# A change to a kernel

A Trainium2 kernel in Tile. Each change is traced through the code before it is run; then its result is given, and at the end why.

## The inputs

From the reference program:

~~~python
D_MODEL = 1024
BATCH = 1
SEQ = 2048
DEPTH = 1
N_META = 16
SWA_HEADS = 8
SWA_KV_HEADS = 2
SWA_HEAD_DIM = 64
SWA_WIDTH = SWA_HEADS * SWA_HEAD_DIM
SWA_KV_WIDTH = SWA_KV_HEADS * SWA_HEAD_DIM
WINDOW = 128
GLA_HEADS = 4
GLA_WIDTH = D_MODEL - SWA_WIDTH
GLA_V_DIM = GLA_WIDTH // GLA_HEADS
GLA_K_DIM = GLA_V_DIM // 2
GLA_K_WIDTH = GLA_HEADS * GLA_K_DIM
GLA_GATE_RANK = 16
GLA_TAU = 16.0
GLA_CHUNK = 64
D_FF = ((8 * D_MODEL + 3 * 256 - 1) // (3 * 256)) * 256
LN_EPS = 1e-5
RMS_EPS = 1e-6
ALPHA = (2.0 * DEPTH) ** 0.25
BETA = (8.0 * DEPTH) ** -0.25
IN_SPLITS = (SWA_WIDTH, SWA_KV_WIDTH, SWA_KV_WIDTH,
             GLA_K_WIDTH, GLA_K_WIDTH, GLA_WIDTH,
             GLA_WIDTH, GLA_GATE_RANK)
D_IN = int(sum(IN_SPLITS))
NEG_INF = -1e30
kernel_name = "hymba_gla_swa_sink_alibi_deepnorm"
_drawn_inputs = setup_inputs
def setup_inputs(seed: int = 0) -> dict:
    key = jax.random.key(seed)
    ks = jax.random.split(key, 20)
    f32 = jnp.float32
    nrm = lambda k, shape, s: jax.random.normal(k, shape, dtype=f32) * s
    col_scale = np.ones((D_IN,), dtype=np.float32)
    off = np.concatenate([[0], np.cumsum(IN_SPLITS)])
    col_scale[off[2]:off[3]] = BETA
    col_scale[off[5]:off[6]] = BETA
    return {
        "x": nrm(ks[0], (BATCH, SEQ, D_MODEL), 1.0),
        "meta_tokens": nrm(ks[1], (N_META, D_MODEL), 1.0),
        "ln_in_g": 1.0 + nrm(ks[2], (D_MODEL,), 0.02),
        "ln_in_b": nrm(ks[3], (D_MODEL,), 0.02),
        "w_in": nrm(ks[4], (DEPTH, D_MODEL, D_IN), D_MODEL ** -0.5) * jnp.asarray(col_scale),
        "b_in": nrm(ks[5], (DEPTH, D_IN), 0.02),
        "w_gate_lr2": nrm(ks[6], (DEPTH, GLA_GATE_RANK, GLA_K_WIDTH), GLA_GATE_RANK ** -0.5),
        "b_gate_lr2": nrm(ks[7], (DEPTH, GLA_K_WIDTH), 0.1),
        "attn_sinks": nrm(ks[8], (DEPTH, SWA_HEADS), 0.5),
        "gla_norm_g": 1.0 + nrm(ks[9], (DEPTH, GLA_V_DIM), 0.02),
        "w_out": nrm(ks[10], (DEPTH, D_MODEL, D_MODEL), BETA * D_MODEL ** -0.5),
        "ln1_g": 1.0 + nrm(ks[11], (DEPTH, D_MODEL), 0.02),
        "ln1_b": nrm(ks[12], (DEPTH, D_MODEL), 0.02),
        "w_ffn_gate": nrm(ks[13], (DEPTH, D_MODEL, D_FF), D_MODEL ** -0.5),
        "w_ffn_up": nrm(ks[14], (DEPTH, D_MODEL, D_FF), D_MODEL ** -0.5),
        "w_ffn_down": nrm(ks[15], (DEPTH, D_FF, D_MODEL), BETA * D_FF ** -0.5),
        "ln2_g": 1.0 + nrm(ks[16], (DEPTH, D_MODEL), 0.02),
        "ln2_b": nrm(ks[17], (DEPTH, D_MODEL), 0.02),
    }
def setup_inputs(seed=0):
    import zlib
    import numpy as np
    out = dict(_drawn_inputs(seed))
    spreads = {}
    factors = {'meta_tokens': 3.889,
     'b_in': 4.463,
     'b_gate_lr2': 5.816,
     'attn_sinks': 8.0,
     'gla_norm_g': 8.0,
     'ln1_g': 2.723,
     'ln1_b': 2.767,
     'ln2_g': 2.86,
     'ln2_b': 2.874}
    for name, (base, spread) in spreads.items():
        noise = np.random.default_rng([zlib.crc32(name.encode()), seed]).standard_normal(out[name].shape)
        drawn = base * np.exp(spread * noise) if base else spread * noise
        out[name] = __import__('jax').numpy.asarray(drawn.astype(out[name].dtype))
    for name, factor in factors.items():
        out[name] = (out[name] * factor).astype(out[name].dtype)
    return out
~~~

## The kernel

This version passes the check below. Parts that the changes do not touch are left out, as marked.

~~~python
from contextlib import ExitStack
import numpy as np
import concourse.bass as bass
import concourse.tile as tile
from concourse import mybir
F32 = mybir.dt.float32
F32R = mybir.dt.float32r
U8 = mybir.dt.uint8
AF = mybir.ActivationFunctionType
ALU = mybir.AluOpType
P = 128
D = 1024
KT = D // P
NM = 16
DFF = 2816
NF = DFF // P
NP = NF // 2
TB = 512
NB = TB // P
EPS_LN = 1e-5
EPS_RMS = 1e-6
ALPHA = 2.0 ** 0.25
SLOPES = [2.0 ** -(h + 1) for h in range(8)]
LEVELS = [64, 32, 16, 8, 4, 2]
UNITS = ["k_s", "v_s", "q_s0", "q_s1", "q_s2", "q_s3", "q_g0", "q_g1", "k_g0", "k_g1", "r0", "r1", "r2", "r3"]
def constants():
# ... lines 27 to 38 left out
    c["c_dist"] = np.concatenate(
        [meta, first, meta - P, comb, meta - 2 * P, comb, meta - 3 * P, comb, meta - 4 * P, comb], axis=1).astype(np.float32)
    lv = np.zeros((P, len(LEVELS) + 1, 64), np.float32)
    for n, s in enumerate(LEVELS + [1]):
        q = i.reshape(-1, 2, s)[:, 1, :].reshape(-1)
# ... lines 44 to 48 left out
    c["c_slope"] = np.concatenate(
        [np.tile(-pair.reshape(1, 8), (P, 1)), np.tile((1.0 / pair).reshape(1, 8), (P, 1)),
         np.repeat(0.125 / pair, 64, axis=1).T], axis=1).astype(np.float32)
    rep = np.tile(np.eye(NM, dtype=np.float32), (1, 8))
# ... lines 53 to 58 left out
def host_layout(inp):
    f = lambda n: np.asarray(inp[n])
    a = {}
    a["x"] = f("x")[0]
# ... lines 63 to 78 left out
    a["w2"] = f("w_gate_lr2")[0]
    a["b2"] = f("b_gate_lr2")[0].reshape(1, 256)
    s = f("attn_sinks")[0]
    a["sinks"] = np.stack([s[:4], s[4:]], 1).reshape(1, 8)
# ... lines 83 to 85 left out
    a["w_o"] = wo[rows].reshape(2, 4, P, 4, 256).transpose(3, 0, 2, 1, 4)
    gu = np.stack([f(n)[0].reshape(2, KT // 2, P, NP, 2, P) for n in ("w_ffn_gate", "w_ffn_up")])
    a["w_gu"] = gu.transpose(4, 5, 1, 3, 0, 2, 6).reshape(NP, 2, 2, P, D)
    a["w_d"] = f("w_ffn_down")[0].reshape(NP, 2, P, 2, 512).transpose(1, 3, 2, 0, 4)
    a["ln1_gt"] = f("ln1_g")[0].reshape(KT, P).T
    a["ln1_bt"] = f("ln1_b")[0].reshape(KT, P).T
    return {k: np.ascontiguousarray(v) for k, v in a.items()}
def body(ctx, tc, t, seq):
    nc = tc.nc
    NSB = seq // TB
    PSUM = bass.MemoryType.PSUM
    r32 = lambda ap: ap.bitcast(F32)
    cp = ctx.enter_context(tc.tile_pool(name="cp", bufs=1))
    dr = ctx.enter_context(tc.tile_pool(name="dr", bufs=1, space=bass.MemoryType.DRAM))
    h_sc = dr.tile([seq, D], F32, name="h_sc")
    n_sc = dr.tile([seq, D], F32, name="n_sc")
    n_scT = [dr.tile([P, KT, TB], F32, name=f"n_scT{s}") for s in range(NSB)]
    TF = min(1024, seq)
    HT = TF // 2
    NTB = seq // TF
    NT = HT // P
    t_sc = [dr.tile([2, P, KT // 2, 2, HT], F32, name=f"t_sc{n}") for n in range(NTB)]
    a_sc = [dr.tile([7, P, NP, HT], F32, name=f"a_sc{n}") for n in range(seq // TF)]
    gqk_sc = dr.tile([NSB * NB, P, 4, P], F32, name="gqk_sc")
    hT_sc = dr.tile([NSB, P, KT, TB], F32, name="hT_sc")
    mS_sc = dr.tile([NSB, P, 4, TB], F32, name="mS_sc")
    def const(name, shape, src, dt=F32):
        c = cp.tile(shape, dt, name=name)
        nc.sync.dma_start(c, src)
        return c
    ident = const("ident", [P, P], t["c_ident"])
    neghalf = cp.tile([P, 4], F32, name="neghalf")
    nc.vector.memset(neghalf, -0.5)
    half = cp.tile([P, 1], F32, name="half")
    nc.vector.memset(half, 0.5)
    warm = cp.tile([P, 1], F32, name="warm")
    nc.scalar.activation(warm, half, AF.Copy)
    def normalise(sm, xt, n, name):
        st = sm(f"st_{name}", [P, 2, 6])
        for c in range(2):
            nc.vector.bn_stats(st[:n, c, :], xt[:n, c * 512 : (c + 1) * 512])
        mv = sm(f"mv_{name}", [P, 2])
        nc.vector.bn_aggr(mv[:n], st[:n].rearrange("p a b -> p (a b)"))
        v = sm(f"lv_{name}", [P, 1])
        nc.vector.tensor_scalar(v[:n], mv[:n, 1:2], EPS_LN, None, op0=ALU.add)
        r = sm(f"lr_{name}", [P, 1])
        nc.gpsimd.tensor_tensor(r[:n], v[:n], neghalf[:n, 0:1], op=ALU.pow)
        m = sm(f"lm_{name}", [P, 1])
        nc.vector.tensor_scalar(m[:n], mv[:n, 0:1], r[:n, 0:1], -1.0, op0=ALU.mult, op1=ALU.mult)
        nc.scalar.activation(xt[:n], xt[:n], AF.Identity, bias=m[:n, 0:1], scale=r[:n, 0:1])
    def affine(xt, g, b, n):
        nc.vector.tensor_tensor(xt[:n], xt[:n], g[:n], op=ALU.mult)
        nc.gpsimd.tensor_tensor(xt[:n], xt[:n], b[:n], op=ALU.add)
    def split_into(hi, lo, src, lo_eng=None):
        nc.scalar.activation(hi, src, AF.Copy)
        (lo_eng or nc.vector).tensor_tensor(lo, src, r32(hi), op=ALU.subtract)
    hm_raw = cp.tile([P, KT, NM], F32, name="hm_raw")
    hm = cp.tile([P, 2, KT, NM], F32R, name="hm")
    def matmuls(out, terms):
        n = len(terms)
        for i, (l, r) in enumerate(terms):
            nc.tensor.matmul(out, l, r, start=(i == 0), stop=(i == n - 1))
    rows = [slice(0, 64), slice(64, 128)]
    kTm = cp.tile([P, 2, NM], F32, name="kTm")
    wpool = ctx.enter_context(tc.tile_pool(name="wpool", bufs=1))
    def staging(name):
        return wpool.tile([P, D], F32, tag="x", name=name, bufs=3)
    def load_split(src, name, lo_eng=None):
        st = staging(f"st_{name}")
        nc.sync.dma_start(st, src)
        hl = wpool.tile([P, 2, D], F32R, tag="whl", name=f"hl_{name}", bufs=4)
        split_into(hl[:, 0, :], hl[:, 1, :], st, lo_eng or nc.gpsimd)
        return hl
    def unit(src, name, c=P, lo_eng=None):
        return load_split(src.rearrange("p k c -> p (k c)"), name, lo_eng).rearrange("p a (k c) -> p a k c", c=c)
    c3 = ctx.enter_context(ExitStack())
    gp = c3.enter_context(tc.tile_pool(name="gp", bufs=1))
    def gla_constants():
        def gconst(name, shape, src, dt=F32):
            c = gp.tile(shape, dt, name=name)
            nc.sync.dma_start(c, src)
            return c
        bu = gconst("gbu", [P, 14], t["b_u"])
# ... lines 169 to 172 left out
        def mask(name, src):
            n = src.shape[1]
            f = staging(f"f_{name}")
            nc.sync.dma_start(f[:, :n], src)
            m = gp.tile([P, n], U8, name=name)
            nc.vector.tensor_copy(m, f[:, :n])
            return m
        eye = mask("eye", t["c_eye"])
        lev = mask("lev", t["c_lev"]).rearrange("p (l q) -> p l q", q=64)
        w2 = gp.tile([48, 256], F32, name="w2s")
        nc.vector.memset(w2, 0.0)
        nc.sync.dma_start(w2[0:16, :], t["w2"])
        nc.sync.dma_start(w2[16:17, :], t["b2"])
        nc.sync.dma_start(w2[32:48, :], t["w2"])
        blr = gp.tile([48, 1], F32, name="blr")
# ... lines 188 to 190 left out
        brh = gp.tile([P, 4], F32, name="brh")
        nc.vector.tensor_scalar(brh, bu[:, 10:14], 0.5, None, op0=ALU.mult)
        brg = gp.tile([P, 4], F32, name="brg")
        nc.vector.tensor_scalar(brg, bu[:, 10:14], gng[:, 0:1], None, op0=ALU.mult)
        wlr = staging("wlr")[:, : KT * 16].rearrange("p (k c) -> p k c", c=16)
        nc.sync.dma_start(wlr, t["w_lr"])
        wlr2 = gp.tile([P, KT, 48], F32R, name="wlr2")
# ... lines 198 to 200 left out
    with ExitStack() as c1:
        hps = [c1.enter_context(tc.tile_pool(name=f"hp{i}", bufs=1)) for i in range(2)]
        mp = c1.enter_context(tc.tile_pool(name="mp", bufs=1))
        wp = c1.enter_context(tc.tile_pool(name="wp", bufs=1))
        psm = c1.enter_context(tc.tile_pool(name="psm", bufs=1, space=PSUM))
        ps = c1.enter_context(tc.tile_pool(name="ps", bufs=1, space=PSUM))
        def load_x(r):
            xt = wp.tile([P, D], F32, tag="xl", name=f"x_{r}", bufs=3)
            nc.sync.dma_start(xt, t["x"][r : r + P, :])
            return xt
        def mconst(name, shape, src, dt=F32):
            c = mp.tile(shape, dt, name=name)
            nc.sync.dma_start(c, src)
            return c
        first = [load_x(0)]
        lng = mconst("lng", [P, D], t["ln_in_g"].partition_broadcast(P))
        first.append(load_x(P))
        lnb = mconst("lnb", [P, D], t["ln_in_b"].partition_broadcast(P))
        first.append(load_x(2 * P))
        first.append(wp.tile([P, D], F32, tag="pr", name="x_last", bufs=2))
        nc.sync.dma_start(first[3], t["x"][3 * P : 4 * P, :])
# ... lines 222 to 230 left out
        sel = mp.tile([P, P], U8, name="sel")
        nc.vector.tensor_copy(sel, self_)
        sinkd = mp.tile([P, 8], F32, name="sinkd")
        nc.vector.tensor_tensor(sinkd, sink, islope, op=ALU.mult)
        bq = mp.tile([P, 4], F32, name="bq")
        nc.vector.tensor_tensor(bq, bu[:, 2:6], qsc, op=ALU.mult)
        khh = mp.tile([P, 2, 704], F32R, name="khh")
        kll = mp.tile([P, 2, 704], F32R, name="kll")
        vn = mp.tile([P, NB + 1, P], F32, name="vn")
        vbd = mp.tile([P, NB, P], F32, name="vbd")
# ... lines 241 to 243 left out
        def t2k(name):
            return wp.tile([P, 512], F32, tag="t2k", name=name, bufs=3)
        def small(name, shape):
            return wp.tile(shape, F32, tag="small", name=name, bufs=12)
        def lsmall(name, shape):
            return wp.tile(shape, F32, tag="lsmall", name=name, bufs=10)
        def mm_psum(name):
            return psm.tile([P, 512], F32, tag="mm", name=name, bufs=2)
        def t_psum(name):
            return ps.tile([P, 4, P], F32, tag="T", name=name, bufs=2)
        def s_psum(name):
            return ps.tile([P, 512], F32, tag="S", name=name, bufs=2)
        def acc_psum(name):
            return ps.tile([P, 512], F32, tag="acc", name=name, bufs=1)
        def load_meta():
            xm = wp.tile([P, D], F32, tag="xl", name="xm", bufs=3)
            nc.sync.dma_start(xm[:NM], t["meta"])
            normalise(lsmall, xm, NM, "meta")
            affine(xm, lng, lnb, NM)
            tp = t_psum("tpm")
            for k in range(KT):
                nc.tensor.transpose(tp[:, k // 4, (k % 4) * NM : (k % 4 + 1) * NM], xm[:NM, k * P : (k + 1) * P], ident[:NM, :NM])
            nc.vector.tensor_copy(hm_raw.rearrange("p (a k) m -> p a (k m)", a=2), tp[:, 0:2, 0 : 4 * NM])
            split_into(hm[:, 0], hm[:, 1], hm_raw)
        def hidden(s):
            h = hps[s % 2].tile([P, 2, KT, TB], F32R, tag="h", name=f"h{s}", bufs=1)
            return h[:, 0], h[:, 1]
        def load_tokens(s, h, ns):
            th, tl = h
            for n in ns:
# ... lines 274 to 281 left out
                for g in range(2):
# ... lines 283 to 286 left out
                    else:
                        tp = ps.tile([P, 4, P], F32, tag="L", name=f"tp{r}_{g}", bufs=1)
# ... lines 289 to 291 left out
                    raw = wp.tile([P, 512], F32, tag="hr", name=f"hr{r}_{g}", bufs=2).rearrange("p (k q) -> p k q", q=P)
# ... lines 293 to 298 left out
        def project(u, s, h, want_meta=False):
            w = unit(t["w_u"][u], f"u{u}_{s}", lo_eng=nc.vector if s == 0 and u < 3 else None)
            terms = lambda a, b: [m for k in range(KT) for m in ((w[:, 0, k, :], a(k)), (w[:, 0, k, :], b(k)), (w[:, 1, k, :], a(k)))]
            pt = mm_psum(f"pu{u}_{s}")
            matmuls(pt, terms(lambda k: h[0][:, k, :], lambda k: h[1][:, k, :]))
            if not want_meta:
                return pt
            pm = acc_psum(f"pm{u}")[:, :NM]
            matmuls(pm, terms(lambda k: hm[:, 0, k, :], lambda k: hm[:, 1, k, :]))
            return pt, pm
        blk = lambda ap: ap.rearrange("p (n q) -> p n q", q=144)
        def k_write(pt, b, n, w, c0, c1_, name):
            raw = t2k(f"kr{name}")[:, : pt.shape[1]]
            nc.scalar.activation(raw, pt, AF.Identity, bias=b)
            v = lambda ap: ap.rearrange("p (n q) -> p n q", q=w).to_broadcast((64, n, w)) if ap.shape[1] == w else ap.rearrange("p (n q) -> p n q", q=w)
            for kv in range(2):
                p = rows[kv]
                for o in rows:
                    nc.scalar.activation(blk(khh[o, kv, P:704])[:, :, c0:c1_], v(raw[p]), AF.Copy)
                for o in rows:
                    nc.gpsimd.tensor_tensor(blk(kll[o, kv, P:704])[:, :, c0:c1_], v(raw[p]),
                                            r32(blk(khh[p, kv, P:704])[:, :, c0:c1_]), op=ALU.subtract)
        def swa_kv(s, h):
# ... lines 322 to 339 left out
            if s == 0:
# ... lines 341 to 344 left out
                vmn = mp.tile([NM, P], F32, name="vmn")
# ... lines 346 to 351 left out
        def swa_q(s, c, h):
            pt = project(2 + c, s, h)
            raw = t2k(f"qraw{s}_{c}")
            b, sc = bq[:, c : c + 1], qsc[:, c : c + 1]
            qs = wp.tile([P, 2, TB], F32R, tag="qs", name=f"qs{s}_{c}", bufs=2)
            nc.scalar.activation(raw, pt, AF.Identity, bias=b, scale=sc)
            for hh in range(2):
                p = rows[hh]
                nc.scalar.activation(qs[p, hh, :], pt[p], AF.Identity, bias=b[p], scale=sc[p])
                nc.gpsimd.tensor_tensor(qs[rows[1 - hh], hh, :], raw[p], r32(qs[p, hh, :]), op=ALU.subtract)
            return qs
        def swa_heads(s, c, qs):
            pr = wp.tile([P, NB, 2, 144], F32, tag="pr", name=f"pr{s}_{c}", bufs=2)
# ... lines 365 to 395 left out
            pmn = wp.tile([P, P], F32, tag="ptm", name=f"pmn{s}_{c}", bufs=2)
            nc.vector.tensor_copy(pmn.rearrange("p (a b m) -> p a b m", a=NB, b=2), pr[:, :, :, 0:NM])
            nc.tensor.transpose(tm[:, 0, :], pmn, ident)
            pm = wp.tile([P, P], F32, tag="ptm", name=f"ptm{s}_{c}", bufs=2)
            nc.scalar.activation(pm, tm[:, 0, :], AF.Copy)
            oa = acc_psum(f"oa{s}_{c}")
            for n2 in range(NB // 2):
# ... lines 403 to 405 left out
                pf = wp.tile([P, 4, P], F32, tag="ptf", name=f"pf{s}_{c}_{n2}", bufs=2)
                pc = wp.tile([P, 4, P], F32, tag="ptc", name=f"pc{s}_{c}_{n2}", bufs=2)
                pp = wp.tile([P, 4, P], F32, tag="ptp", name=f"pp{s}_{c}_{n2}", bufs=2)
# ... lines 409 to 418 left out
            on = wp.tile([P, 512], F32, tag="on", name=f"on{s}_{c}", bufs=2)
# ... lines 420 to 425 left out
            mr = wp.tile([P, 512], F32, tag="on", name=f"ms{s}_{c}", bufs=2)
            nc.scalar.activation(mr, to.rearrange("p n q -> p (n q)"), AF.Copy)
            (nc.scalar if s == NSB - 1 else nc.sync).dma_start(mS_sc[s, :, c, :], mr)
        def gla_qk(s, c, h):
            u = 6 + c
            pt = project(u, s, h, s == 0 and c >= 2)
            if s == 0 and c >= 2:
                pt, pm = pt
                nc.scalar.activation(kTm[:, c - 2, :], pm, AF.Identity, bias=bu[:, u : u + 1])
            raw = wp.tile([P, 512], F32, tag="gr", name=f"gr{s}_{c}", bufs=2)
            nc.scalar.activation(raw, pt, AF.Identity, bias=bu[:, u : u + 1])
            (nc.scalar if s == NSB - 1 else nc.sync).dma_start(gqk_sc[s * NB : (s + 1) * NB, :, c, :].rearrange("n p q -> p n q"), raw.rearrange("p (n q) -> p n q", q=P))
# ... lines 438 to 441 left out
        qs = swa_q(0, 0, hs)
# ... lines 443 to 460 left out
    EARLY = ["b11", "t2", "t1", "b21"]
    hops = ctx.enter_context(ExitStack())
    hops1 = ctx.enter_context(ExitStack())
    pools = {}
    def quarter(tb, kh, th, k, n):
        c = tb * TF + th * HT
        k0 = kh * (KT // 2) + k
        return n_scT[c // TB][:, k0 : k0 + n, c % TB : c % TB + HT]
    def combine(tb, k, tile_):
        def load(kh, th):
            x = tile_(f"cb{tb}_{k}_{kh}{th}")
            nc.sync.dma_start(x, quarter(tb, kh, th, k, 1)[:, 0, :])
            return x
        def op(f, o, x, y, how):
            i, j = COMBINED[f]
            nc.vector.tensor_tensor(o, x, y, op=how)
            nc.sync.dma_start(t_sc[tb][i, :, k, j], o)
# ... lines 478 to 483 left out
    SOURCE = {"b11": (0, 0), "b21": (1, 0), "b22": (1, 1)}
    COMBINED = {"t2": (0, 0), "t1": (0, 1), "t4": (1, 0), "t3": (1, 1)}
    def make(f, tb):
        pool = pools["hop1" if f in EARLY else "hop2"]
        x = pool.tile([P, 2, KT // 2, HT], F32R, tag=f"h_{f}", name=f"h_{f}_{tb}", bufs=1)
        for k in range(KT // 2):
            raw = pools["hop1"].tile([P, HT], F32, tag="mk", name=f"r_{f}{tb}_{k}", bufs=3)
            if f in SOURCE:
                nc.sync.dma_start(raw, quarter(tb, *SOURCE[f], k, 1)[:, 0, :])
            else:
                i, j = COMBINED[f]
                nc.sync.dma_start(raw, t_sc[tb][i, :, k, j])
            split_into(x[:, 0, k], x[:, 1, k], raw, nc.vector if k % 2 else nc.gpsimd)
        return x
    c1 = ctx.enter_context(ExitStack())
    op_ = c1.enter_context(tc.tile_pool(name="go", bufs=1, side="right", reuse_waits="tile"))
    psm = c1.enter_context(tc.tile_pool(name="gpsm", bufs=1, space=PSUM, reuse_waits="tile"))
    ps = c1.enter_context(tc.tile_pool(name="gps", bufs=1, space=PSUM, reuse_waits="tile"))
    ps3 = c3.enter_context(tc.tile_pool(name="gps3", bufs=1, space=PSUM, side="right", reuse_waits="tile"))
    hp = c3.enter_context(tc.tile_pool(name="gh", bufs=1, reuse_waits="tile"))
    wp1 = c3.enter_context(tc.tile_pool(name="gw1", bufs=1, reuse_waits="tile"))
    wp = c3.enter_context(tc.tile_pool(name="gw", bufs=1, reuse_waits="tile"))
    def t2k(name):
        return wp1.tile([P, 512], F32, tag="t2k", name=name, bufs=2)
    def small(name, shape):
        return wp.tile(shape, F32, tag="small", name=name, bufs=8)
    def osmall(name, shape):
        return op_.tile(shape, F32, tag="osmall", name=name, bufs=10)
    g1t, b1t = (op_.tile([P, KT], F32, name=x) for x in ("g1t", "b1t"))
    nc.scalar.dma_start(g1t, t["ln1_gt"])
    nc.scalar.dma_start(b1t, t["ln1_bt"])
    state = wp.tile([P, 2, 2, P], F32, name="state")
    amats = [wp.tile([P, 4, P], F32, name=f"amat{i}") for i in range(1)]
    xq = [wp.tile([P, 2, 2, 64], F32, name=f"xq{i}") for i in range(2)]
    for a in [state] + amats + xq:
        nc.gpsimd.memset(a, 0.0)
    def mm_psum(name):
        return psm.tile([P, 512], F32, tag="mm", name=name, bufs=2)
    def t_psum(name):
        return ps.tile([P, 4, P], F32, tag="T", name=name, bufs=2)
    def s_psum(name):
        return ps3.tile([P, 512], F32, tag="S", name=name, bufs=2)
    def acc_psum(name):
        return ps3.tile([P, 512], F32, tag="acc", name=name, bufs=2)
    def load_hidden(s):
        h = hp.tile([P, 2, KT, TB], F32R, tag="h", name=f"gh{s}", bufs=1)
        th, tl = h[:, 0], h[:, 1]
        for k in range(0, KT, 2):
            raw = staging(f"gh{s}_{k}").rearrange("p (k q) -> p k q", q=TB)
            nc.sync.dma_start(raw, hT_sc[s, :, k : k + 2, :])
            split_into(th[:, k : k + 2], tl[:, k : k + 2], raw)
        return th, tl
    def load_swa(s):
        mh = op_.tile([P, 4, TB], F32R, tag="msh", name=f"msh{s}", bufs=1)
        ml = op_.tile([P, 4, TB], F32R, tag="msl", name=f"msl{s}", bufs=1)
        for k in range(0, 4, 2):
            raw = staging(f"gm{s}_{k}").rearrange("p (k q) -> p k q", q=TB)
            nc.sync.dma_start(raw, mS_sc[s, :, k : k + 2, :])
            split_into(mh[:, k : k + 2], ml[:, k : k + 2], raw)
        return mh, ml
    def terms3(w, h, l):
        o = []
        for k in range(KT):
            wh, wl = w(k)
            o += [(wh, h(k)), (wh, l(k)), (wl, h(k))]
        return o
    def project(u, s, h):
        hl = unit(t["w_u"][u], f"u{u}_{s}")
        pt = mm_psum(f"pu{u}_{s}")
        matmuls(pt, terms3(lambda k: (hl[:, 0, k, :], hl[:, 1, k, :]), lambda k: h[0][:, k, :], lambda k: h[1][:, k, :]))
        return pt
    def gla_project(s, h):
# ... lines 556 to 570 left out
        nc.scalar.activation(tt, tt, AF.Tanh, scale=0.5)
        nc.scalar.activation(tt, tt, AF.Ln, bias=half, scale=0.5)
        decay = []
        for n2 in range(NB // 2):
# ... lines 575 to 579 left out
            decay.append(wp1.tile([P, 512], F32, tag="dc", name=f"dc{s}_{n2}", bufs=3))
            nc.scalar.activation(decay[n2], bp, AF.Copy)
        if s == 0:
            pl = mm_psum("plm")
            matmuls(pl[:48, :NM], [(wlr2[:, k, :], hm[:, a, k, :]) for k in range(KT) for a in range(2)])
            gm = gp.tile([48, NM], F32, name="glm")
# ... lines 586 to 588 left out
            lm = op_.tile([NM, 256], F32, tag="gmh", name="lgm", bufs=5)
            tm = wp.tile([NM, 256], F32, tag="kn", name="tgm", bufs=3)
# ... lines 591 to 595 left out
        vg = [wp1.tile([P, 512], F32, tag="vg", name=f"vg{s}_{n}", bufs=5) for n in range(NB)]
        vgm = op_.tile([NM, 512], F32, tag="gmh", name="vgm", bufs=5) if s == 0 else None
# ... lines 598 to 600 left out
            def vterms(lh, ll):
                o = []
                for k in range(KT):
                    m = hl[k // 4]
                    o += [(lh(k), m[:, 0, k % 4, :]), (ll(k), m[:, 0, k % 4, :]), (lh(k), m[:, 1, k % 4, :])]
                return o
# ... lines 607 to 615 left out
        if s == 0:
# ... lines 617 to 619 left out
            bm = gp.tile([P, 2, NM], F32, name="bm")
            nc.scalar.activation(bm, bp[:, 0 : 2 * NM].rearrange("p (j m) -> p j m", m=NM), AF.Copy)
            em = gp.tile([P, 2, NM], F32, name="em")
# ... lines 623 to 628 left out
            kn = wp.tile([NM, 2, P], F32, tag="kn", name="knm", bufs=3)
# ... lines 630 to 637 left out
        gs = [wp.tile([P, 4, P], F32, tag="gg", name=f"g{s}_{n}", bufs=5) for n in range(NB)]
# ... lines 639 to 647 left out
    def gla_chunk(s, n, pj):
        decay, vg, gs = pj
        g = s * NB + n
        gqk = wp.tile([P, 4, P], F32, tag="gqk", name=f"gqk{g}", bufs=2)
# ... lines 652 to 655 left out
        ea = [wp.tile([P, 3 * 256], F32, tag=f"e{i}", name=f"e{i}_{g}", bufs=2) for i in range(2)]
        eb = wp.tile([P, 640], F32, tag="e2", name=f"e2_{g}", bufs=2)
# ... lines 658 to 673 left out
        b1 = b.rearrange("p (b r) -> p b r", r=2)
# ... lines 675 to 682 left out
        qk = wp.tile([P, 2, P], F32, tag="kn", name=f"qk{g}", bufs=3)
        nc.gpsimd.tensor_tensor(qk, q3, k3, op=ALU.mult)
        for i, c in enumerate(LEVELS + [1]):
# ... lines 686 to 704 left out
            if c == 64:
                nc.vector.tensor_copy(am[0:64, :, 64:128], o[0:64].rearrange("p (h q) -> p h q", q=64))
            else:
                av = am.rearrange("p h (b r c) -> p h b r c", r=2, c=c)[:, :, :, 1, :]
                mk = lev[:, i : i + 1, :].to_broadcast((P, 4, 64)).rearrange("p h (b c) -> p h b c", c=c)
# ... lines 710 to 721 left out
        kn = wp.tile([P, 2, P], F32, tag="kn", name=f"kn{g}", bufs=3)
        nc.scalar.activation(kn, tk2[:, 0:2, :], AF.Copy)
        sp = acc_psum(f"sp{g}")
        for j in range(2):
            nc.tensor.matmul(sp[:, 256 * j : 256 * j + 256], kn[:, j, :], vg[n][:, 256 * j : 256 * j + 256], start=True, stop=True)
        for j in range(2):
            for hh in range(2):
                nc.vector.scalar_tensor_tensor(state[rows[hh], j, hh, :], state[rows[hh], j, hh, :], dec[rows[hh], j : j + 1],
                                               sp[rows[hh], 256 * j + P * hh : 256 * j + P * hh + P], op0=ALU.mult, op1=ALU.add)
        ss = small(f"ss{g}", [P, 4])
        on = wp.tile([P, 512], F32, tag="og", name=f"ogn{g}", bufs=2)
        for h in range(4):
            nc.scalar.activation(on[:, P * h : P * h + P], op[:, P * h : P * h + P], AF.Square, accum_out=ss[:, h : h + 1])
        rv, rs = small(f"rv{g}", [P, 4]), small(f"rs{g}", [P, 4])
        nc.vector.tensor_scalar(rv, ss, 1.0 / 32.0, 256.0 * EPS_RMS, op0=ALU.mult, op1=ALU.add)
        nc.gpsimd.tensor_tensor(rs, rv, neghalf, op=ALU.pow)
        for h in range(4):
            nc.scalar.activation(on[:, P * h : P * h + P], op[:, P * h : P * h + P], AF.Copy, scale=rs[:, h : h + 1])
        tp = t_psum(f"ot{g}")
        for h in range(4):
            nc.tensor.transpose(tp[:, h, :], on[:, P * h : P * h + P], ident)
        mr = wp.tile([P, 512], F32, tag="og", name=f"mr{g}", bufs=2).rearrange("p (h q) -> p h q", q=P)
        nc.vector.tensor_tensor(mr, tp, gs[n], op=ALU.mult)
        mh = op_.tile([P, 4, P], F32R, tag="gmh", name=f"gmh{g}", bufs=5)
        ml = op_.tile([P, 4, P], F32R, tag="gml", name=f"gml{g}", bufs=5)
        split_into(mh, ml, mr, nc.gpsimd)
        return mh, ml
    def out_project(s, sh, sl, gm):
        ys = []
        for n in range(NB):
            y = op_.tile([P, D], F32, tag="yo", name=f"yo{s}_{n}", bufs=4)
            r = s * TB + n * P
            nc.sync.dma_start(y, h_sc[r : r + P, :])
            ys.append(y)
        for qd in range(4):
            cs = slice(256 * qd, 256 * qd + 256)
            hl = [unit(t["w_o"][qd, q], f"o{s}_{qd}_{q}", 256) for q in range(2)]
            for n in range(NB):
                q = slice(n * P, (n + 1) * P)
                pt = mm_psum(f"po{s}_{n}_{qd}")
                terms = []
                for k in range(KT):
                    m = hl[k // 4]
                    lh = sh[:, k, q] if k < 4 else gm[n][0][:, k - 4, :]
                    ll = sl[:, k, q] if k < 4 else gm[n][1][:, k - 4, :]
                    terms += [(lh, m[:, 0, k % 4, :]), (ll, m[:, 0, k % 4, :]), (lh, m[:, 1, k % 4, :])]
                matmuls(pt[:, :256], terms)
                nc.vector.scalar_tensor_tensor(ys[n][:, cs], ys[n][:, cs], ALPHA, pt[:, :256], op0=ALU.mult, op1=ALU.add)
        for n in range(NB):
            r = s * TB + n * P
            normalise(osmall, ys[n], P, f"o{r}")
            nc.sync.dma_start(n_sc[r : r + P, :], ys[n])
        for k in range(KT):
# ... lines 775 to 777 left out
            nt = op_.tile([P, TB], F32, tag="nt", name=f"ntr{s}_{k}", bufs=2)
            nc.scalar.activation(nt, tp.rearrange("p n q -> p (n q)"), AF.Identity, bias=b1t[:, k : k + 1], scale=g1t[:, k : k + 1])
            nc.sync.dma_start(n_scT[s][:, k, :], nt)
    pj = gla_project(0, load_hidden(0))
    prev = None
    for s in range(NSB):
        gm = [gla_chunk(s, n, pj) for n in range(NB)]
        if prev is not None:
            out_project(*prev)
        if s == NSB - 1:
            for k in range(KT // 2):
                combine(0, k, lambda n: staging(n)[:, 0:HT])
        if s + 1 < NSB:
            pj = gla_project(s + 1, load_hidden(s + 1))
        prev = (s, *load_swa(s), gm)
    c3.close()
    psA = hops.enter_context(tc.tile_pool(name="psA", bufs=1, space=PSUM, side="right", reuse_waits="tile"))
    fp = hops.enter_context(tc.tile_pool(name="fp", bufs=1, reuse_waits="tile"))
    pools["hop1"] = hops1.enter_context(tc.tile_pool(name="hop1", bufs=1, reuse_waits="tile"))
    ops = {f: make(f, 0) for f in EARLY}
    BEFORE = ["b11", "t2", "t1"]
    banks = [0]
    def bank(name):
        banks[0] += 1
        first = banks[0] <= 2 * len(EARLY) or (banks[0] - 1) % 8 < 4
        pool, tag = (psA, "a") if first else (pools["psB"], "b")
        return pool.tile([P, 512], F32, tag=tag, name=name, bufs=4)
    MULS = ["1", "6", "7", "4", "5", "2", "3"]
    def dsmall(name, shape):
        return pools["rp"].tile(shape, F32, tag="dsmall", name=name, bufs=12)
    def load(pool, tag, src, p0, npr, W):
        x = pool.tile([P, D], F32, tag=tag, name=f"{tag}_{p0}", bufs=4)[:, : npr * W]
        nc.sync.dma_start(x.rearrange("p (a b) -> p a b", b=W), src[:, p0 : p0 + npr, :])
        return x
    def parts(pool, tag, x, name, eng):
        hl = pool.tile([P, 2, D], F32R, tag=tag, name=name, bufs=4)[:, :, : x.shape[1]]
        split_into(hl[:, 0, :], hl[:, 1, :], x, eng)
        return hl
    def sub(o, x, y):
        nc.gpsimd.tensor_tensor(o, x, y, op=ALU.subtract)
    def a_factors(tb, p0, npr):
        for i in range(7):
            x = load(pools["dp"], "rA", a_sc[tb][i], p0, npr, HT)
            yield parts(pools["dp"], "pA", x, f"A{i}", nc.vector if i % 2 else nc.gpsimd)
    def b_factors(p0, npr):
        b11, b12, b22, b21 = (load(fp, "x2", t["w_d"][i, j], p0, npr, 512) for i, j in ((0, 0), (0, 1), (1, 1), (1, 0)))
        t1 = fp.tile([P, D], F32, tag="s1", name=f"t1_{p0}", bufs=1)[:, : npr * 512]
        hl = lambda x, i, eng: parts(wpool, "whl", x, f"B{i}", eng)
        yield hl(b11, 0, nc.gpsimd)
        sub(t1, b12, b11)
        sub(b11, b22, t1)
        sub(b12, b22, b12)
        yield hl(b11, 1, nc.vector)
        yield hl(b12, 2, nc.vector)
        sub(b11, b21, b11)
        yield hl(b11, 3, nc.vector)
        yield hl(t1, 4, nc.vector)
        yield hl(b21, 5, nc.vector)
        yield hl(b22, 6, nc.vector)
    def accumulate(o, x, y, eng=None):
        (eng or nc.vector).tensor_tensor(o, x, y, op=ALU.add)
    def residual(tb, n, i, j, tag):
        r = tb * TF + i * HT + n * P
        w = slice(512 * j, 512 * j + 512)
        y = fp.tile([P, 512], F32, tag=tag, name=f"res{r}_{j}", bufs=2)
        nc.sync.dma_start(y, n_sc[r : r + P, w])
        nc.gpsimd.tensor_tensor(y, y, rows_["g1"][:, w], op=ALU.mult)
        return y
    def finish(tb, n, i, y, eng):
        r = tb * TF + i * HT + n * P
        normalise(dsmall, y, P, f"ln2_{r}")
        late.append((r, y, eng))
    def store_late():
        r, y, eng = late.pop(0)
        nc.vector.tensor_tensor(y, y, rows_["g2"], op=ALU.mult)
        eng.tensor_tensor(y, y, rows_["b2"], op=ALU.add)
        nc.sync.dma_start(t["out"][r : r + P, :], y)
    GROUPS = [(0, 1)] + [(p, 2) for p in range(1, NP, 2)]
    STEPS = []
    for tb in range(NTB):
        for gi in range(len(GROUPS)):
            ms = [MULS[:3], MULS[3:5], MULS[5:]] if gi == len(GROUPS) - 1 else [MULS]
            for m in ms:
                STEPS += [(tb, gi, (q,)) for q in m] if len(m) != 2 else [(tb, gi, tuple(m))]
    gens, factors, acc, r22, late = {}, {}, {}, {}, []
    def prepare(tb, gi, qs):
        if (tb, gi) not in gens:
            p0, npr = GROUPS[gi]
            gens[tb, gi] = a_factors(tb, p0, npr), b_factors(p0, npr)
        for q in qs:
            factors[tb, gi, q] = [next(x) for x in gens[tb, gi]]
    def multiply(tb, gi, q, n):
        npr = GROUPS[gi][1]
        ha, hb = factors[tb, gi, q]
        pt = bank(f"d{tb}_{gi}_{q}_{n}")
        terms = []
        for pr in range(npr):
            ca = slice(pr * HT + n * P, pr * HT + n * P + P)
            cb = slice(pr * 512, pr * 512 + 512)
            terms += [(ha[:, a, ca], hb[:, b, cb]) for a, b in ((0, 0), (1, 0), (0, 1))]
        matmuls(pt, terms)
        if gi == 0:
            acc[q, n] = pools["acc"].tile([P, 512], F32, tag=f"c{q}", name=f"c{tb}_{q}_{n}", bufs=NT)
            if q in "245":
                accumulate(acc[q, n], pt, rows_["b1"][:, 512:] if q == "5" else rows_["b1"][:, 0:512])
            else:
                nc.scalar.activation(acc[q, n], pt, AF.Copy)
        else:
            accumulate(acc[q, n], acc[q, n], pt)
        for at, m, i, j in ((1, "2", 0, 0), (2, "4", 1, 0), (3, "3", 0, 1)):
            if gi == at and m == q:
                accumulate(acc[q, n], acc[q, n], residual(tb, n, i, j, "u4"))
        if gi == len(GROUPS) - 2 and q == "5":
            r22[n] = residual(tb, n, 1, 1, ("p1", "u2")[n // 2])
    LOOK = 3
    rows_ = {}
    def start_down():
        for n in ("rp", "dp"):
            pools[n] = hops2.enter_context(tc.tile_pool(name=n, bufs=1, reuse_waits="tile"))
        for x, src in (("g1", "ln1_g"), ("b1", "ln1_b"), ("g2", "ln2_g"), ("b2", "ln2_b")):
            rows_[x] = pools["rp"].tile([P, D], F32, name=x)
        for k in range(LOOK):
            prepare(*STEPS[k])
        for x, src in (("g1", "ln1_g"), ("b1", "ln1_b"), ("g2", "ln2_g"), ("b2", "ln2_b")):
            nc.sync.dma_start(rows_[x], t[src].partition_broadcast(P))
        for x in ("g1", "b1"):
            nc.gpsimd.tensor_scalar(rows_[x], rows_[x], ALPHA, None, op0=ALU.mult)
    hops2 = ctx.enter_context(ExitStack())
    c2 = ctx.enter_context(ExitStack())
    def weights(p, tb):
        nm = f"{tb}_{p}"
        raw = {}
        for a, (i, j) in (("a11", (0, 0)), ("a21", (1, 0)), ("a22", (1, 1)), ("a12", (0, 1))):
            raw[a] = fp.tile([P, D], F32, tag="x2", name=f"{a}_{nm}", bufs=4)
            nc.sync.dma_start(raw[a], t["w_gu"][p, i, j])
        a11, a12, a21, a22 = (raw[a] for a in ("a11", "a12", "a21", "a22"))
        def parts(x, name, eng=None):
            hl = wpool.tile([P, 2, D], F32R, tag="whl", name=f"{name}_{nm}", bufs=4)
            split_into(hl[:, 0, :], hl[:, 1, :], x, eng or nc.gpsimd)
            return hl
        sub = lambda o, x, y: nc.gpsimd.tensor_tensor(o, x, y, op=ALU.subtract)
        s1 = fp.tile([P, D], F32, tag="s1", name=f"s1_{nm}", bufs=1)
        yield parts(a11, "pa11")
        nc.gpsimd.tensor_tensor(s1, a21, a22, op=ALU.add)
        sub(a21, a11, a21)
        sub(a11, s1, a11)
        yield parts(a11, "ps2")
        yield parts(s1, "ps1", nc.vector)
        yield parts(a12, "pa12")
        yield parts(a21, "ps3", nc.vector)
        sub(a12, a12, a11)
        yield parts(a22, "pa22")
        yield parts(a12, "ps4", nc.vector)
    def gate(g, u, tt):
        nc.scalar.activation(tt, g, AF.Tanh, scale=0.5)
        nc.vector.scalar_tensor_tensor(tt, tt, 1.0, g, op0=ALU.add, op1=ALU.mult)
        nc.vector.scalar_tensor_tensor(tt, tt, 0.5, u, op0=ALU.mult, op1=ALU.mult)
        return tt
    def finish_mixing():
        out_project(*prev)
        c1.close()
        pools["psB"] = hops.enter_context(tc.tile_pool(name="psB", bufs=1, space=PSUM, reuse_waits="tile"))
        pools["hop2"] = c2.enter_context(tc.tile_pool(name="hop2", bufs=1, side="right", reuse_waits="tile"))
        ops.update({f: make(f, 0) for f in ("t3", "t4", "b22")})
    for tb in range(NTB):
        for p in range(NP):
            nm = f"{tb}_{p}"
            tl = lambda tag, n: [fp.tile([P, HT], F32, tag=tag, name=f"{n}{w}_{nm}", bufs=2) for w in range(2)]
            w = weights(p, tb)
            store = lambda i, x: nc.sync.dma_start(a_sc[tb][i, :, p, :], x)
            two = lambda x: staging(f"{x}_{nm}")[:, 0 : 2 * HT].rearrange("p (a q) -> p a q", q=HT)
            s4 = fp.tile([P, HT], F32, tag="s4", name=f"s4_{nm}", bufs=1)
            def product(f):
                hl, x = next(w), ops[f]
                out = []
                for m in range(2):
                    pt = bank(f"{f}{m}_{nm}")
                    terms = []
                    for k in range(KT // 2):
                        c = slice(512 * m + P * k, 512 * m + P * k + P)
                        terms += [(hl[:, a, c], x[:, b, k, :]) for a, b in ((0, 0), (0, 1), (1, 0))]
                    matmuls(pt, terms)
                    out.append(pt)
                if p == NP - 1 and tb + 1 < NTB:
                    ops[f] = make(f, tb + 1)
                if (tb, p, f) == (0, 0, BEFORE[-1]):
                    finish_mixing()
                return out
            def add(o, x, y):
                for i in range(2):
                    nc.vector.tensor_tensor(o[i], x[i], y[i], op=ALU.add)
            p1, u2, u4 = tl("p1", "p1"), tl("u2", "u2"), tl("u4", "u4")
            for o, x in zip(p1, product("b11")):
                nc.scalar.activation(o, x, AF.Copy)
            add(u2, p1, product("t2"))
            add(u4, u2, product("t1"))
            add(p1, p1, product("b21"))
            sa = two("sa")
            c11 = gate(*p1, sa[:, 0])
            store(0, c11)
            p7 = product("t3")
            add(u2, u2, p7)
            c22 = tl("p1", "c22")
            add(c22, u4, p7)
            sb = two("sb")
            c22 = gate(*c22, sb[:, 0])
            store(3, c22)
            add(u2, u2, product("t4"))
            c21 = gate(*u2, sb[:, 1])
            store(5, c21)
            add(u4, u4, product("b22"))
            if tb == 0 and NTB > 1 and 2 <= p < 2 + KT // 2:
                combine(1, p - 2, lambda n: pools["hop1"].tile([P, HT], F32, tag="mk", name=n, bufs=3))
            if (tb, p) == (NTB - 1, NP - 1):
                hops1.close()
                start_down()
            c12 = gate(*u4, sa[:, 1])
            sc = two("sc")
            nc.gpsimd.tensor_tensor(sc[:, 0], c12, c22, op=ALU.add)
            store(4, sc[:, 0])
            nc.gpsimd.tensor_tensor(sc[:, 1], sc[:, 0], c11, op=ALU.subtract)
            store(1, sc[:, 1])
            nc.gpsimd.tensor_tensor(c12, c11, c12, op=ALU.subtract)
            store(2, c12)
            nc.gpsimd.tensor_tensor(s4, c21, sc[:, 1], op=ALU.subtract)
            store(6, s4)
    c2.close()
    pools["acc"] = hops2.enter_context(tc.tile_pool(name="accp", bufs=1, side="right", reuse_waits="tile"))
    for k in range(len(STEPS)):
        if 0 < k <= len(STEPS) - LOOK:
            prepare(*STEPS[k + LOOK - 1])
        tb, gi, qs = STEPS[k]
        for n in range(NT):
            for q in qs:
                multiply(tb, gi, q, n)
            if gi < len(GROUPS) - 1:
                continue
            c = lambda q: acc[q, n]
            if qs == ("6",):
                accumulate(c("6"), c("6"), c("1"), nc.gpsimd)
            elif qs == ("7",):
                accumulate(c("7"), c("7"), c("6"), nc.gpsimd)
            elif qs == ("4", "5"):
                y = staging(f"y{tb}_1_{n}")
                accumulate(y[:, 0:512], c("4"), c("7"), nc.gpsimd)
                accumulate(y[:, 512:], c("7"), c("5"))
                accumulate(c("5"), c("5"), c("6"), nc.gpsimd)
                accumulate(y[:, 512:], y[:, 512:], r22[n])
                finish(tb, n, 1, y, nc.vector)
                if len(late) > 1:
                    store_late()
            elif qs == ("2", "3"):
                y = staging(f"y{tb}_0_{n}")
                accumulate(y[:, 0:512], c("2"), c("1"), nc.gpsimd)
                accumulate(y[:, 512:], c("3"), c("5"))
                finish(tb, n, 0, y, nc.gpsimd if tb + 1 < NTB else nc.vector)
                if len(late) > 1:
                    store_late()
    while late:
        store_late()
def build(nc, seq, arrays):
    t = {}
    for n, a in arrays.items():
        t[n] = nc.dram_tensor(n, a.shape, mybir.dt.from_np(a.dtype), kind="ExternalInput").ap()
    t["out"] = nc.dram_tensor("out", (seq, D), F32, kind="ExternalOutput").ap()
    with tile.TileContext(nc, schedule_with_timeline_sim=True) as tc:
        with ExitStack() as ctx:
            body(ctx, tc, t, seq)
def kernel(**inputs):
    import concourse.bacc as bacc
    from concourse.bass_utils import run_bass_kernel_spmd
    nc = bacc.Bacc("TRN2", target_bir_lowering=False, num_devices=1)
    arrays = host_layout(inputs)
    arrays.update(constants())
    seq = arrays["x"].shape[0]
    build(nc, seq, arrays)
    r = run_bass_kernel_spmd(nc, [arrays], core_ids=[0])
    return r.results[0]["out"].reshape(1, seq, D)
~~~

## The check

Each version is built for the chip and then run in the instruction-level simulator with its race detector on. The run must end, and the outputs must be finite and agree with the reference within bounds. A version can fail by a data race, a semaphore race, a deadlock, NaN or inf, wrong values, a read of memory that it has not written, or a refusal by the build. The simulator fills memory that was never written with NaN and refuses most reads of bytes that still belong to an earlier tile. Tile gives a tile its slot at its first write; tiles of one tag take their slots in the order in which the code first writes them, while other ready work may be reordered; a deadlock over slots is found when the kernel is built. The race detector takes semaphore waits and drains, with what follows from them, as order. Queue order serves between TensorE's matmuls and transposes, except in the row-tile case below; on another engine it does not order a compute instruction's write after an earlier compute instruction's read, whatever the distance. It also counts as data races, when nothing orders them, two engines on one PSUM bank and 32-partition quadrant, reads included; two matmuls from different row tiles of one tiling mode into one bank and quadrant; and two Pool instructions in which different Q7 cores both read or both write the same 16 partitions, the cores being counted from each operand's start partition. A wait on an engine's compute instruction covers its earlier compute instructions. Most reads of SBUF or PSUM bytes last written under another tensor's name are refused, padding included.

## Change 1, to the kernel above

~~~diff
--- before.py
+++ after.py
@@ -105,6 +105,7 @@
     NTB = seq // TF
     NT = HT // P
     t_sc = [dr.tile([2, P, KT // 2, 2, HT], F32, name=f"t_sc{n}") for n in range(NTB)]
+    c12_sc = [dr.tile([P, 1, HT], F32, name=f"c12_sc{n}") for n in range(NTB)]
     a_sc = [dr.tile([7, P, NP, HT], F32, name=f"a_sc{n}") for n in range(seq // TF)]
     gqk_sc = dr.tile([NSB * NB, P, 4, P], F32, name="gqk_sc")
     hT_sc = dr.tile([NSB, P, KT, TB], F32, name="hT_sc")
@@ -834,6 +835,17 @@
         yield hl(t1, 4, nc.vector)
         yield hl(b21, 5, nc.vector)
         yield hl(b22, 6, nc.vector)
+    def last_factors(tb):
+        src = {(0, 0): a_sc[tb][0], (1, 0): a_sc[tb][5], (0, 1): c12_sc[tb], (1, 1): a_sc[tb][3]}
+        for i in (1, 0):
+            x = pools["dp"].tile([P, D], F32, tag="rA", name=f"xA{tb}_{i}", bufs=4)
+            w = fp.tile([P, D], F32, tag="x2", name=f"xB{tb}_{i}", bufs=4)
+            for j in range(2):
+                a, p0 = src[j, i], 0 if (j, i) == (0, 1) else NP - 1
+                nc.sync.dma_start(x[:, HT * j : HT * j + HT], a[:, p0, :])
+                nc.sync.dma_start(w[:, 512 * j : 512 * j + 512], t["w_d"][i, j][:, NP - 1, :])
+            factors[tb, "a", i] = parts(pools["dp"], "pA", x, f"lA{tb}_{i}", LA[i])
+            factors[tb, "b", i] = parts(wpool, "whl", w, f"lB{tb}_{i}", LB[i])
     def accumulate(o, x, y, eng=None):
         (eng or nc.vector).tensor_tensor(o, x, y, op=ALU.add)
     def residual(tb, n, i, j, tag):
@@ -843,29 +855,35 @@
         nc.sync.dma_start(y, n_sc[r : r + P, w])
         nc.gpsimd.tensor_tensor(y, y, rows_["g1"][:, w], op=ALU.mult)
         return y
-    def finish(tb, n, i, y, eng):
+    def finish(tb, n, i, y, sums, eng):
         r = tb * TF + i * HT + n * P
-        normalise(dsmall, y, P, f"ln2_{r}")
-        late.append((r, y, eng))
+        m = dsmall(f"m2_{r}", [P, 1])
+        nc.vector.tensor_scalar(m, sums[:, 0:1], sums[:, 1:2], -1.0 / D, op0=ALU.add, op1=ALU.mult)
+        sq = pools["rp"].tile([P, D], F32, tag="sq", name=f"sq{r}", bufs=1)
+        ss = dsmall(f"ss2_{r}", [P, 1])
+        nc.scalar.activation(sq, y, AF.Square, bias=m, accum_out=ss)
+        late.append((r, y, m, ss, eng))
     def store_late():
-        r, y, eng = late.pop(0)
-        nc.vector.tensor_tensor(y, y, rows_["g2"], op=ALU.mult)
-        eng.tensor_tensor(y, y, rows_["b2"], op=ALU.add)
+        r, y, m, ss, eng = late.pop(0)
+        nc.vector.tensor_scalar(ss, ss, D * EPS_LN, None, op0=ALU.add)
+        rs = dsmall(f"rs2_{r}", [P, 1])
+        nc.gpsimd.tensor_tensor(rs, ss, neghalf[:, 0:1], op=ALU.pow)
+        nc.vector.scalar_tensor_tensor(y, y, m, rows_["g2"], op0=ALU.add, op1=ALU.mult)
+        eng.scalar_tensor_tensor(y, y, rs, rows_["b2"], op0=ALU.mult, op1=ALU.add)
         nc.sync.dma_start(t["out"][r : r + P, :], y)
-    GROUPS = [(0, 1)] + [(p, 2) for p in range(1, NP, 2)]
+    GROUPS = [(p, 2) for p in range(0, NP - 1, 2)]
+    LA = LB = [nc.gpsimd, nc.vector]
     STEPS = []
     for tb in range(NTB):
-        for gi in range(len(GROUPS)):
-            ms = [MULS[:3], MULS[3:5], MULS[5:]] if gi == len(GROUPS) - 1 else [MULS]
-            for m in ms:
-                STEPS += [(tb, gi, (q,)) for q in m] if len(m) != 2 else [(tb, gi, tuple(m))]
+        STEPS += [(tb, gi, q) for gi in range(len(GROUPS)) for q in MULS] + [(tb, None, None)]
     gens, factors, acc, r22, late = {}, {}, {}, {}, []
-    def prepare(tb, gi, qs):
+    def prepare(tb, gi, q):
+        if gi is None:
+            return last_factors(tb)
         if (tb, gi) not in gens:
             p0, npr = GROUPS[gi]
             gens[tb, gi] = a_factors(tb, p0, npr), b_factors(p0, npr)
-        for q in qs:
-            factors[tb, gi, q] = [next(x) for x in gens[tb, gi]]
+        factors[tb, gi, q] = [next(x) for x in gens[tb, gi]]
     def multiply(tb, gi, q, n):
         npr = GROUPS[gi][1]
         ha, hb = factors[tb, gi, q]
@@ -877,7 +895,12 @@
             terms += [(ha[:, a, ca], hb[:, b, cb]) for a, b in ((0, 0), (1, 0), (0, 1))]
         matmuls(pt, terms)
         if gi == 0:
-            acc[q, n] = pools["acc"].tile([P, 512], F32, tag=f"c{q}", name=f"c{tb}_{q}_{n}", bufs=NT)
+            if q in "165":
+                acc[q, n] = pools["acc"].tile([P, 512], F32, tag=f"c{q}", name=f"c{tb}_{q}_{n}", bufs=NT)
+            elif q in "72":
+                i = int(q == "7")
+                y = acc[i, n] = pools["acc"].tile([P, D], F32, tag=f"y{i}", name=f"y{tb}_{i}_{n}", bufs=NT)
+                acc["24"[i], n], acc["37"[i], n] = y[:, 0:512], y[:, 512:]
             if q in "245":
                 accumulate(acc[q, n], pt, rows_["b1"][:, 512:] if q == "5" else rows_["b1"][:, 0:512])
             else:
@@ -887,8 +910,34 @@
         for at, m, i, j in ((1, "2", 0, 0), (2, "4", 1, 0), (3, "3", 0, 1)):
             if gi == at and m == q:
                 accumulate(acc[q, n], acc[q, n], residual(tb, n, i, j, "u4"))
-        if gi == len(GROUPS) - 2 and q == "5":
-            r22[n] = residual(tb, n, 1, 1, ("p1", "u2")[n // 2])
+        if gi == len(GROUPS) - 1:
+            if q == "7":
+                r22[n] = residual(tb, n, 1, 1, ("p1", "u2")[n // 2])
+            c = lambda x: acc[x, n]
+            for m, x, y, eng in COMBINE:
+                if m == q:
+                    accumulate(c(x), c(x), c(y) if y else r22[n], eng)
+    V, G = nc.vector, nc.gpsimd
+    COMBINE = [("6", "6", "1", G), ("7", "7", "6", G), ("4", "4", "7", G), ("5", "7", "5", V), ("5", "7", None, V),
+               ("5", "5", "6", G), ("2", "2", "1", V), ("3", "3", "5", V)]
+    def multiply_last(tb, n, i):
+        y = acc[i, n]
+        ha = factors[tb, "a", i]
+        sums = dsmall(f"sm2_{tb}_{i}_{n}", [P, 2])
+        for j in range(2):
+            pt = bank(f"dl{tb}_{n}_{i}_{j}")
+            terms = []
+            for f in range(2):
+                ca = slice(f * HT + n * P, f * HT + n * P + P)
+                terms += [(ha[:, a, ca], factors[tb, "b", f][:, b, 512 * j : 512 * j + 512]) for a, b in ((0, 0), (1, 0), (0, 1))]
+            matmuls(pt, terms)
+            w = slice(512 * j, 512 * j + 512)
+            nc.vector.tensor_tensor_reduce(y[:, w], y[:, w], pt, scale=1.0, scalar=0.0,
+                                           op0=ALU.add, op1=ALU.add, accum_out=sums[:, j : j + 1])
+        finish(tb, n, i, y, sums, AFF[tb == NTB - 1][i][n])
+        if len(late) > 1:
+            store_late()
+    AFF = [[[V] * 4] * 2, [[G, V, G, V], [G, V, G, V]]]
     LOOK = 3
     rows_ = {}
     def start_down():
@@ -900,8 +949,8 @@
             prepare(*STEPS[k])
         for x, src in (("g1", "ln1_g"), ("b1", "ln1_b"), ("g2", "ln2_g"), ("b2", "ln2_b")):
             nc.sync.dma_start(rows_[x], t[src].partition_broadcast(P))
-        for x in ("g1", "b1"):
-            nc.gpsimd.tensor_scalar(rows_[x], rows_[x], ALPHA, None, op0=ALU.mult)
+        for x, by in (("g1", ALPHA), ("b1", ALPHA), ("g2", D ** 0.5)):
+            nc.scalar.activation(rows_[x], rows_[x], AF.Copy, scale=by)
     hops2 = ctx.enter_context(ExitStack())
     c2 = ctx.enter_context(ExitStack())
     def weights(p, tb):
@@ -992,6 +1041,9 @@
                 hops1.close()
                 start_down()
             c12 = gate(*u4, sa[:, 1])
+            if p == NP - 1:
+                nc.sync.dma_start(c12_sc[tb][:, 0, :], c12)
+                continue
             sc = two("sc")
             nc.gpsimd.tensor_tensor(sc[:, 0], c12, c22, op=ALU.add)
             store(4, sc[:, 0])
@@ -1006,33 +1058,14 @@
     for k in range(len(STEPS)):
         if 0 < k <= len(STEPS) - LOOK:
             prepare(*STEPS[k + LOOK - 1])
-        tb, gi, qs = STEPS[k]
-        for n in range(NT):
-            for q in qs:
+        tb, gi, q = STEPS[k]
+        if gi is None:
+            for i in (1, 0):
+                for n in range(NT):
+                    multiply_last(tb, n, i)
+        else:
+            for n in range(NT):
                 multiply(tb, gi, q, n)
-            if gi < len(GROUPS) - 1:
-                continue
-            c = lambda q: acc[q, n]
-            if qs == ("6",):
-                accumulate(c("6"), c("6"), c("1"), nc.gpsimd)
-            elif qs == ("7",):
-                accumulate(c("7"), c("7"), c("6"), nc.gpsimd)
-            elif qs == ("4", "5"):
-                y = staging(f"y{tb}_1_{n}")
-                accumulate(y[:, 0:512], c("4"), c("7"), nc.gpsimd)
-                accumulate(y[:, 512:], c("7"), c("5"))
-                accumulate(c("5"), c("5"), c("6"), nc.gpsimd)
-                accumulate(y[:, 512:], y[:, 512:], r22[n])
-                finish(tb, n, 1, y, nc.vector)
-                if len(late) > 1:
-                    store_late()
-            elif qs == ("2", "3"):
-                y = staging(f"y{tb}_0_{n}")
-                accumulate(y[:, 0:512], c("2"), c("1"), nc.gpsimd)
-                accumulate(y[:, 512:], c("3"), c("5"))
-                finish(tb, n, 0, y, nc.gpsimd if tb + 1 < NTB else nc.vector)
-                if len(late) > 1:
-                    store_late()
     while late:
         store_late()
 def build(nc, seq, arrays):
~~~

### Trace

1. Hunks in order.
   - `c12_sc[n]`: new DRAM tiles [P, 1, HT].
   - `last_factors`: tags rA, x2, pA, whl; DRAM `a_sc` rows 0, 3, 5, `c12_sc`, `w_d`.
   - `finish`/`store_late`: new `sq` tag in rp (1 buffer), dsmall tiles m2, ss2, rs2; `late` holds five fields.
   - `GROUPS`, `STEPS`, `prepare`: pairs from p = 0, one step with `gi` None per tb.
   - `multiply`: tags c1, c6, c5 plus y0, y1 of [P, D], `bufs=NT`; `COMBINE` in the last group.
   - `multiply_last`: two banks per (i, n), `tensor_tensor_reduce`, sums in dsmall.
   - `start_down`: row scaling moves to ScalarE and includes g2.
   - Gate loop: at p = NP-1, c12 is stored and `continue` skips rows 4, 1, 2, 6.
   - Main loop: the combining block and staging `y` are removed.

2. Coverage. NP = 11, so `range(0, NP - 1, 2)` gives p = 0, 2, 4, 6, 8, five groups covering pairs 0 to 9. Pair 10 is left to `last_factors`. Is a skipped `a_sc` row read? At p = 10 rows 0, 3, 5 are stored before `continue`; `last_factors` reads exactly those, plus `c12_sc[tb]` at index 0. `a_factors` stops at pair 9. Closed.

3. Block indices. `w_gu[p, i, j]` has i as the feature half and j as the contraction half. With `SOURCE` b21 = (1, 0), c21 is feature half 1, token half 0. `src[j, i]` maps (1, 0) to row 5 = c21, (0, 1) to c12 and (1, 1) to row 3 = c22. `multiply_last` takes `f * HT` from x of token half i and `factors[tb, "b", f]`, which holds `w_d[f, j]` side by side. The sum over f is an ordinary block product. Widths: 2 * 512 = 1024 = D. Closed.

4. Combination. MULS is 1, 6, 7, 4, 5, 2, 3. At gi = 0, q = "7" makes y1 with acc "4" = y[:, 0:512] and acc "7" = y[:, 512:], before "4" is written. q = "2" makes y0, with "3" its right half. In gi = 4: c6 += c1, c7 += c6, c4 += c7, then at "5" c7 += c5 and r22, c5 += c6, later c2 += c1, c3 += c5. The old results were c4+c7, c7+c5+r22, c2+c1, c3+c5 with the same updated terms; they match. r22 is set at q = "7", before "5". Int keys (1, n) do not collide with string keys ("1", n).

5. Norm. m = -(s0 + s1)/D; Square with bias m sums to D * var; adding D * EPS_LN and raising to -0.5 gives 1/sqrt(D(var+eps)); g2 is scaled by sqrt(D). Algebra correct. `tensor_tensor_reduce` on VectorE takes one PSUM tensor, `pt`, and one SBUF tensor, `y`; the PSUM limit of one tensor input is kept. For the last tb, `eng` may be GpSimd, with operands y, rs, b2 all in SBUF, so no PSUM is touched. Whether that engine has this operation, the Trainium skill does not say.

6. Space, per partition, in bytes after `c2.close()`. Printed cp: ident 512, neghalf, half and warm 96, hm_raw 512, hm 1024, kTm 128 = 2272. wpool: 12288 + 32768 = 45056. fp: 16384 + 4096 + 3 * 4096 + 2048 = 34816. rp: 16384 + 4096 + 12 * 32 = 20864. dp: 16384 + 32768 = 49152. acc: 3 * 4 * 2048 + 2 * 4 * 4096 = 57344, as the old seven tags. Total 209504, against about 208 KiB. It fits by about 3,300 on the printed allocations. rp + dp = 70016 also fits inside hop1's former 65536 + 6144 = 71680.

7. dsmall rotation within one tb. Each trip first writes sums, m2, ss2, then rs2 of the preceding entry: four tiles. m2 of trip k is last read in the `store_late` of trip k+1; its slot is wanted three trips later. Twelve slots suffice within a tb.

8. Lifetime of y across tb. seq = 2048 and TF = 1024, so NTB = 2, and HT = 512 gives NT = 4. In tb 0's last step eight `finish` calls append: i = 1, n = 0..3, then i = 0, n = 0..3. `if len(late) > 1: store_late()` pops after the second to the eighth, seven pops. Left in `late`: y0 of n = 3. Its remaining readers and writers, `scalar_tensor_tensor(y, ...)` and the DMA to `out`, are written in the code only at tb 1's last step, when its first `multiply_last` makes the length 2.

9. Who wants that slot earlier? tb 1, gi 0, q = "2" calls `pools["acc"].tile([P, D], ... tag="y0", bufs=NT)` for n = 0..3. Slots of tb 0's n = 0, 1, 2 are free after their stores. The fourth y0 tile needs the slot of tb 0's n = 3, which is not released until the store that the code places in tb 1's last step. In the earlier version the leftover y sat in tag "x" with three slots and did not hold an accumulator.

10. Can that late store be moved ahead? It needs `rs2`, a dsmall tile. Tiles of one tag are first written in code order, and before it stand `sm2_1_1_0`, m2 and ss2 of tb 1's i = 1, n = 0. `sm2_1_1_0` is first written by `tensor_tensor_reduce` reading bank `dl1_0_1_0`. So the store must follow tb 1's first last-step product.

11. Can that product run while y0 of n = 3 is blocked? y1 of n = 0 itself does not depend on y0, so the banks decide. The bank of `d1_0_2_3` cannot be evacuated, since `accumulate(acc["2", 3], pt, ...)` has no destination; the same holds for `d1_0_3_3`, whose destination is the right half of the same tile. Each later group adds two more: q "2" and "3" at n = 3. There are four slots in tag "a" and four in tag "b". Each q takes four banks of one tag and the tag alternates by q, so q "2" and q "3" strand one bank in each tag per group. After gi = 0..3 all four slots of both tags are stranded. gi = 4 has no bank, and `dl1_0_1_0`, later in its tag's order, cannot be written.

12. The cycle: y0 slot waits for the tb 0 store; the store waits for rs2 behind sm2 of tb 1; sm2 waits for a `dl1` bank; the banks wait for accumulation into y0 of n = 3. Allowed reordering does not break it, because both tag orders are fixed.

13. Remaining places. y1's four tiles are all stored within tb 0, so q = "7" of tb 1 is served. `sq` has no reader and is rewritten by ScalarE only, with Tile's semaphores between tiles. rA and x2 in `last_factors` take two tiles each in code order, within four slots. Its four parts use two pA and two whl slots, and both tags have four.

14. Weighing. Arithmetic, coverage and space hold on the printed lines. The slot cycle over tag "y0" follows on every schedule with NTB = 2, and is found when the kernel is built. A refusal of an operation by the builder is only possible and unsupported. The forecast is a deadlock over slots.

Verdict before the run: it deadlocks (chance of passing: 4 in 100).

### Result

The version was refused by the build.

~~~text
ValueError: I-20301: Engine Pool is invalid for TensorScalarPtr instruction. Must be DVE. A scalar_tensor_tensor runs only on the Vector engine (DVE), and the compiler refuses the program. Use nc.vector.scalar_tensor_tensor
  line 1078, in build: body(ctx, tc, t, seq)
  line 1065, in body: multiply_last(tb, n, i)
  line 939, in multiply_last: store_late()
  line 872, in store_late: eng.scalar_tensor_tensor(y, y, rs, rows_["b2"], op0=ALU.mult, op1=ALU.add)
~~~

## Trying a fix

The message says that `scalar_tensor_tensor` is invalid on Pool. Line 872 issues it through `eng`, which `finish` queued from `AFF[tb == NTB - 1][i][n]`; the change set `G` at n = 0 and 2 of the last tb. There the second `multiply_last` pops the entry of i = 1, n = 0, whose engine is `G`. Step 5 left this open and step 14 set it aside. The engine has to be VectorE; `AFF` is the one place that names Pool for it, so `V` goes there and the fused form stays. The refusal precedes slot assignment, so the y0 cycle of steps 8 to 12 is still untested. Emptying `late` inside each tb's last step cures that too.

~~~diff
--- before.py
+++ after.py
@@ -938,5 +938,5 @@
         if len(late) > 1:
             store_late()
-    AFF = [[[V] * 4] * 2, [[G, V, G, V], [G, V, G, V]]]
+    AFF = [[[V] * 4] * 2] * 2
     LOOK = 3
     rows_ = {}
@@ -1064,9 +1064,9 @@
                 for n in range(NT):
                     multiply_last(tb, n, i)
+            while late:
+                store_late()
         else:
             for n in range(NT):
                 multiply(tb, gi, q, n)
-    while late:
-        store_late()
 def build(nc, seq, arrays):
     t = {}
~~~

Every `scalar_tensor_tensor` now runs on VectorE. The eighth y of each tb is stored before the next tb asks for a y0 slot, so the cycle is gone. The early drain adds one rs2 tile per tb, within twelve dsmall slots. Around the last step four pA and four whl tiles are live, exactly their slots. Space stays at 209504 bytes. The remaining risk is a fault that the early refusal hid, such as the unwritten s4 tile at p = 10. Chance of passing: 77 in 100.

The patched version passed the check.

The run confirms that the patched version builds and agrees with the reference; it was not run on a chip. The patch cures the refusal and gives up Pool's share of the last affine pass. No run tested the moved drain alone, so the slot cycle is not proven. The forecast's "adds one rs2 tile per tb" is false: each tb still has eight, and the drain only moves tb 0's eighth before tb 1.

## Why change 1 failed

A `scalar_tensor_tensor` runs only on VectorE; the rule comes from the build's message. Before the change the last compute step of `store_late` also went through `eng`, sometimes `nc.gpsimd`, but issued `eng.tensor_tensor`, which the passing kernel uses on Pool elsewhere too, for example in `affine`. Fusing the scale by `rs` with the addition of b2 changed the operation and kept the free choice of engine.

On a chip. The build refuses this version, so no program exists and nothing reaches a chip.

The trace in hindsight. Step 5 stood on the fatal line and checked only that its operands lie in SBUF. In the printed code each earlier `scalar_tensor_tensor` is `nc.vector`, while the Pool compute calls are `tensor_tensor`, `tensor_scalar` and `memset`, so this operation was new to Pool.

Step 14 called a refusal "only possible and unsupported" and ranked it below the slot cycle. That order is wrong: `eng.scalar_tensor_tensor` is issued while `body` is traced, whereas scheduling and slot allocation come on leaving the `TileContext`.

The cycle of steps 8 to 12 was never put to the test. Its counts hold on recount: seven pops, y0 of n = 3 left over, and four banks per tag stranded after gi = 3. The patched version drains `late` inside each tb's last step and so does not have it. The total of 209504 bytes in step 6 also recounts.

To carry over. When a change calls an operation through an engine variable, expand the table that fills it and check each engine and operation pair for legality, starting with pairs the passing code never uses. Rank such a refusal ahead of any deadlock over slots, which is found only at scheduling.
